# A change to a kernel

A Trainium2 kernel in Tile for eight cores. Each change is traced through the code before it is run; then its result is given, and at the end why.

## The reference

~~~python
import math
import jax, jax.numpy as jnp
from jax import lax
import numpy as np
D_MODEL = 2048
BATCH = 1
SEQ = 512
DEPTH = 1
CHUNK = 64
LEFT_CHUNKS = 8
BAND = LEFT_CHUNKS + 1
N_HEADS = 16
HEAD_DIM = 64
ATTN_WIDTH = N_HEADS * HEAD_DIM
MAX_REL = 128
POOL_WINDOWS = (2, 4, 8, 16)
N_POOL_GROUPS = len(POOL_WINDOWS)
POOL_WIDTH = D_MODEL // 2
POOL_GROUP = POOL_WIDTH // N_POOL_GROUPS
IN_WIDTH = 3 * ATTN_WIDTH + POOL_WIDTH + 2 * D_MODEL
D_FF = ((8 * D_MODEL + 3 * 256 - 1) // (3 * 256)) * 256
EPS = 1e-6
NEG_INF = -1e30
kernel_name = "hybrid_chunk_attn_pool_gated_block"
def rms_norm(x, g):
    xf = x.astype(jnp.float32)
    y = xf * lax.rsqrt(jnp.mean(xf * xf, axis=-1, keepdims=True) + EPS)
    return (y * g.astype(jnp.float32)).astype(x.dtype)
def chunked_rel_attention(q, k, v, rel_bias):
    B, S, _ = q.shape
    nc = S // CHUNK
    qc = q.reshape(B, nc, CHUNK, N_HEADS, HEAD_DIM)
    pad = ((0, 0), (LEFT_CHUNKS * CHUNK, 0), (0, 0))
    kp = jnp.pad(k, pad).reshape(B, nc + LEFT_CHUNKS, CHUNK, N_HEADS, HEAD_DIM)
    vp = jnp.pad(v, pad).reshape(B, nc + LEFT_CHUNKS, CHUNK, N_HEADS, HEAD_DIM)
    band_idx = jnp.arange(nc)[:, None] + jnp.arange(BAND)[None, :]
    kb = kp[:, band_idx].reshape(B, nc, BAND * CHUNK, N_HEADS, HEAD_DIM)
    vb = vp[:, band_idx].reshape(B, nc, BAND * CHUNK, N_HEADS, HEAD_DIM)
    scale = 1.0 / math.sqrt(HEAD_DIM)
    s = jnp.einsum('bnihd,bnjhd->bhnij', qc, kb).astype(jnp.float32) * scale
    i = jnp.arange(CHUNK)
    j = jnp.arange(BAND * CHUNK)
    dist = LEFT_CHUNKS * CHUNK + i[:, None] - j[None, :]
    rel_idx = jnp.clip(dist, -MAX_REL, MAX_REL) + MAX_REL
    bias = rel_bias.astype(jnp.float32)[:, rel_idx]
    key_pos = (jnp.arange(nc)[:, None] - LEFT_CHUNKS) * CHUNK + j[None, :]
    valid = key_pos >= 0
    s = s + bias[None, :, None]
    s = jnp.where(valid[None, None, :, None, :], s, NEG_INF)
    p = jax.nn.softmax(s, axis=-1).astype(v.dtype)
    o = jnp.einsum('bhnij,bnjhd->bnihd', p, vb)
    return o.reshape(B, S, ATTN_WIDTH)
def multiscale_pool(u, pool_w, pool_scale):
    B, S, _ = u.shape
    uf = u.astype(jnp.float32)
    cs = jnp.concatenate([jnp.zeros((B, 1, POOL_WIDTH), jnp.float32),
                          jnp.cumsum(uf, axis=1)], axis=1)
    t = jnp.arange(S)
    outs = []
    for g, w in enumerate(POOL_WINDOWS):
        sl = slice(g * POOL_GROUP, (g + 1) * POOL_GROUP)
        lo = jnp.maximum(t + 1 - w, 0)
        cnt = (t + 1 - lo).astype(jnp.float32)[None, :, None]
        mean = (cs[:, 1:, sl] - cs[:, lo, sl]) / cnt
        outs.append(mean - uf[..., sl])
    d = jnp.stack(outs, axis=2).astype(u.dtype)
    y = jnp.einsum('bsgc,gce->bsge', d, pool_w).reshape(B, S, POOL_WIDTH)
    return y * pool_scale
def swiglu(h, w_gate_up, w_down):
    gu = h @ w_gate_up
    gate, up = gu[..., :D_FF], gu[..., D_FF:]
    return (jax.nn.silu(gate) * up) @ w_down
def setup_float32(seed: int = 0) -> dict:
    key = jax.random.key(0)
    ks = jax.random.split(key, 16)
    f32 = jnp.float32
    def nrm(k, shape, fan_in):
        return jax.random.normal(k, shape, f32) * (fan_in ** -0.5)
    def gain(k, shape):
        return 1.0 + 0.02 * jax.random.normal(k, shape, f32)
    return {
        "x": jax.random.normal(ks[0], (BATCH, SEQ, D_MODEL), f32),
        "norm_mix": gain(ks[1], (DEPTH, D_MODEL)),
        "w_in": nrm(ks[2], (DEPTH, D_MODEL, IN_WIDTH), D_MODEL),
        "rel_bias": 0.1 * jax.random.normal(ks[3], (DEPTH, N_HEADS, 2 * MAX_REL + 1), f32),
        "pool_w": nrm(ks[4], (DEPTH, N_POOL_GROUPS, POOL_GROUP, POOL_GROUP), POOL_GROUP),
        "pool_scale": gain(ks[5], (DEPTH, POOL_WIDTH)),
        "w_branch_a": nrm(ks[6], (DEPTH, ATTN_WIDTH, D_MODEL), ATTN_WIDTH),
        "w_branch_b": nrm(ks[7], (DEPTH, POOL_WIDTH, D_MODEL), POOL_WIDTH),
        "w_out": nrm(ks[8], (DEPTH, D_MODEL, D_MODEL), D_MODEL),
        "norm_ffn": gain(ks[9], (DEPTH, D_MODEL)),
        "w_gate_up": nrm(ks[10], (DEPTH, D_MODEL, 2 * D_FF), D_MODEL),
        "w_down": nrm(ks[11], (DEPTH, D_FF, D_MODEL), D_FF),
        "norm_final": gain(ks[12], (D_MODEL,)),
    }
def reference_float32(x, norm_mix, w_in, rel_bias, pool_w, pool_scale, w_branch_a, w_branch_b,
              w_out, norm_ffn, w_gate_up, w_down, norm_final):
    a0 = 3 * ATTN_WIDTH
    a1 = a0 + POOL_WIDTH
    a2 = a1 + D_MODEL
    for l in range(DEPTH):
        h = rms_norm(x, norm_mix[l])
        z = h @ w_in[l]
        q = z[..., :ATTN_WIDTH]
        k = z[..., ATTN_WIDTH:2 * ATTN_WIDTH]
        v = z[..., 2 * ATTN_WIDTH:a0]
        u = z[..., a0:a1]
        gate_a = jax.nn.sigmoid(z[..., a1:a2])
        gate_b = jax.nn.sigmoid(z[..., a2:])
        y_a = chunked_rel_attention(q, k, v, rel_bias[l])
        y_b = multiscale_pool(u, pool_w[l], pool_scale[l])
        merged = gate_a * (y_a @ w_branch_a[l]) + gate_b * (y_b @ w_branch_b[l])
        x = x + merged @ w_out[l]
        x = x + swiglu(rms_norm(x, norm_ffn[l]), w_gate_up[l], w_down[l])
    return rms_norm(x, norm_final)
_drawn_inputs = setup_float32
def setup_float32(seed=0):
    import zlib
    import numpy as np
    out = dict(_drawn_inputs(seed))
    spreads = {}
    factors = {'norm_mix': 5.199,
     'rel_bias': 8.0,
     'pool_scale': 5.705,
     'norm_ffn': 14.193,
     'norm_final': 8.448}
    for name, (base, spread) in spreads.items():
        noise = np.random.default_rng([zlib.crc32(name.encode()), seed]).standard_normal(out[name].shape)
        drawn = base * np.exp(spread * noise) if base else spread * noise
        out[name] = __import__('jax').numpy.asarray(drawn.astype(out[name].dtype))
    for name, factor in factors.items():
        out[name] = (out[name] * factor).astype(out[name].dtype)
    return out
def setup_inputs():
    return {k: jnp.asarray(v).astype(jnp.bfloat16) for k, v in setup_float32(0).items()}
def reference(**inputs):
    out = reference_float32(**{k: v.astype(jnp.float32) for k, v in inputs.items()})
    return jax.tree.map(lambda v: v.astype(jnp.bfloat16), out)
~~~

## The kernel

This version passes the check below. Parts that the changes do not touch are left out, as marked.

~~~python
import math
from contextlib import ExitStack
import ml_dtypes
import numpy as np
import concourse.bass as bass
import concourse.tile as tile
from concourse import mybir
BF = mybir.dt.bfloat16
F32 = mybir.dt.float32
I32 = mybir.dt.int32
ACT = mybir.ActivationFunctionType
ALU = mybir.AluOpType
AX = mybir.AxisListType
ALL = ("core_a", "core_b", "hbm")
GROUPS = [list(range(8))]
D = 2048
S = 512
FF = 5632
FFC = 704
EPS = 1e-6
def input_shard_spec():
    return {
        "w_branch_a": (None, None, ALL),
        "w_branch_b": (None, None, ALL),
        "w_out": (None, None, ALL),
        "w_down": (None, None, ALL),
    }
# ... lines 28 to 40 left out
def kernel(tc, ins, outs):
# ... lines 42 to 47 left out
    pid = nc.partition_id(engines=[mybir.EngineType.SP])
    es = ExitStack()
    with es:
# ... lines 51 to 53 left out
        sp = es.enter_context(tc.sbuf_pool(name="sp", bufs=2))
        ps = es.enter_context(tc.psum_pool(name="ps", bufs=1))
        def mm_ps(nm="mm"):
            return ps.tile([128, 512], F32, tag="mm", bufs=6, name=nm)
        def tr_ps(nm="tr"):
            return ps.tile([128, 1024], BF, tag="tr", bufs=2, name=nm)
        anti_t = cp.tile([128, 128], BF, name="anti")
        anti = anti_t[:]
        ones_t = cp.tile([128, 2], BF, name="ones")
        ones = ones_t[:, 0:1]
        ident_t = cp.tile([128, 128], BF, name="ident")
# ... lines 65 to 68 left out
        wa = wp.tile([128, 8, 256], BF, name="wa")
        wc = wp.tile([128, 8, 256], BF, name="wc")
        wo = wp.tile([128, 16, 256], BF, name="wo")
        wgu = wp.tile([128, 16, 2 * FFC], BF, name="wgu")
        mall = [rp.tile([128, 8, 520], BF, name=f"mall{h}") for h in range(2)]
        xall = [rp.tile([128, 8, 516], BF, name=f"xall{h}") for h in range(2)]
        yall = xall
        ypay = [rp.tile([128, 512], BF, name=f"ypay{h}") for h in range(2)]
        mpay = [rp.tile([128, 512], BF, name=f"mpay{h}") for h in range(2)]
        xpay = [rp.tile([128, 516], BF, name=f"xpay{h}") for h in range(2)]
        Rb = cp.tile([128, 512], F32, name="Rb")
        R2b = cp.tile([128, 512], F32, name="R2b")
        rcol = cp.tile([128, 4], F32, name="rcol")
        tg = cp.tile([128, 2, 4, 256], BF, name="tg")
        x1 = [cp.tile([128, 2, 256], BF, name=f"x1_{h}") for h in range(2)]
        aT = [cp.tile([128, 6, 256], BF, name=f"aT{h}") for h in range(2)]
        gv = cp.tile([16, 128], BF, name="gv")
        gv2 = cp.tile([10, 128], BF, name="gv2")
        gT = cp.tile([128, 26], F32, name="gT")
        gfin = cp.tile([128, 256], BF, name="gfin")
        gmix, psc, gffn = gT[:, 0:16], gT[:, 16:24], gT[:, 24:26]
        mhalf = cp.tile([128, 2], F32, name="mhalf")
# ... lines 91 to 95 left out
        warm = cp.tile([128, 512], BF, name="warm")
        nc.vector.memset(warm[:], 1.0)
        s1 = es.enter_context(ExitStack())
        s1p = s1.enter_context(tc.sbuf_pool(name="s1p", bufs=1))
        xT = s1p.tile([128, 16, 512], BF, name="xT")
        win = s1p.tile([128, 16, 1024], BF, name="win")
        qk = s1p.tile([128, 2, 512], BF, name="qk")
        vu = s1p.tile([128, 4, 256], BF, name="vu")
        han = s1p.tile([128, 2, 2, 128], BF, name="han")
        band = s1p.tile([128, 3, 128], BF, name="band")
        pwT = s1p.tile([128, 2, 1024], BF, name="pwT")
        xo = cp.tile([128, 2, 512], BF, name="xo")
        rbx = ypay[1][0:2, :]
        rfar = s1p.tile([2, 1], F32, name="rfar")
        sqj = wc[:].rearrange("p k n -> p (k n)")
        xr = [s1p.tile([128, 2048], BF, name=f"xr{t}", tag="xr", bufs=2) for t in range(4)]
        wb = s1p.tile([128, 8, 256], BF, name="wb")
        dp = es.enter_context(tc.tile_pool(name="dp", bufs=1, space=bass.MemoryType.DRAM))
        rbd = dp.tile([2, 512], BF, name="rbd")
        ld = nc.sync.dma_start
        lda = nc.scalar.dma_start
        def wcols(k0, n, ks=slice(0, 16)):
            return w_in[128 * ks.start:128 * ks.stop, bass.ds(pid * n + k0, n)].rearrange("(k p) n -> p k n", p=128)
        def loads_a():
            lda(out=gv[:], in_=ins["norm_mix"][0].rearrange("(k p) -> k p", p=128))
            for c in (0, 1024):
                ld(out=xr[0][:, c:c + 1024], in_=x[0:128, c:c + 1024])
            ld(out=xr[1][:], in_=x[128:256, :])
            ld(out=rbx[:, 0:257], in_=rb[bass.ds(pid * 2, 2), :])
            for k in range(0, 16, 4):
                ld(out=win[:, k:k + 4, 512:768], in_=wcols(4096, 256, slice(k, k + 4)))
            for k in range(0, 16, 8):
                ld(out=win[:, k:k + 8, 768:1024], in_=wcols(6144, 256, slice(k, k + 8)))
        def loads_b():
            nc.vector.tensor_copy(rfar[:], rbx[:, 256:257])
            nc.vector.tensor_scalar(rbx[:, 0:257], rbx[:, 0:257], rfar[:], 8.0, op0=ALU.subtract, op1=ALU.mult)
            nc.vector.memset(rbx[:, 257:512], 0.0)
            ld(out=rbd[:], in_=rbx)
            ld(out=win[:, :, 0:128], in_=wcols(0, 128))
            src = rbd[0:1, 1:129]
            for h in range(2):
                ld(out=han[:, h], in_=bass.AP(tensor=src.tensor, offset=src.offset + 512 * h, ap=[[1, 128], [128, 2], [1, 128]]))
            for k in range(0, 16, 8):
                ld(out=win[:, k:k + 8, 128:256], in_=wcols(1024, 128, slice(k, k + 8)))
            for b in range(2):
                nc.sync.dma_start_transpose(out=xT[:, 8 * b:8 * b + 8, 256:512], in_=x[256:512, 1024 * b:1024 * b + 1024])
            for n, c0 in enumerate((2048, 3072)):
                ld(out=win[:, :, 256 + n * 128:384 + n * 128], in_=wcols(c0, 128))
            ld(out=xr[2][:], in_=x[256:384, :])
            ld(out=xr[3][:], in_=x[384:512, :])
            ld(out=band[:], in_=band_d[bass.ds((pid // 2) * 128, 128), :].rearrange("p (a t) -> p a t", a=3))
            ld(out=wb[:], in_=ins["w_branch_b"][0].rearrange("(k p) n -> p k n", p=128))
            nc.sync.dma_start_transpose(out=pwT[:], in_=ins["pool_w"][0].rearrange("g c e -> (g c) e"))
            nc.sync.dma_start_transpose(out=xo[:], in_=x[:, bass.ds(pid * 256, 256)])
            ld(out=gv2[0:8, :], in_=ins["pool_scale"][0].rearrange("(k p) -> k p", p=128))
            ld(out=gv2[8:10, :], in_=ins["norm_ffn"][0, bass.ds(pid * 256, 256)].rearrange("(k p) -> k p", p=128))
            ld(out=wa[:], in_=ins["w_branch_a"][0].rearrange("(k p) n -> p k n", p=128))
        wguv = ins["w_gate_up"][0]
        def load_gu(pieces):
            for c0, f0, w, k0, k1 in pieces:
                nc.gpsimd.memset(wgu[0:1, k0:k0 + 1, c0:c0 + 1], 0.0)
            for c0, f0, w, k0, k1 in pieces:
                ld(out=wgu[:, k0:k1, c0:c0 + w],
                   in_=wguv[k0 * 128:k1 * 128, bass.ds(pid * FFC + f0, w)].rearrange("(k p) n -> p k n", p=128))
        GA = [(0, 0, 704, k, k + 4) for k in range(0, 16, 4)]
        UP = [(768, FF, 640, k, k + 4) for k in range(0, 16, 4)]
        UL = [(704, FF + 640, 64, 0, 16)]
        mm = nc.tensor.matmul
        def rstd(dst, ss):
            nc.vector.tensor_scalar(dst, ss, 1.0 / D, EPS, op0=ALU.mult, op1=ALU.add)
            nc.gpsimd.tensor_tensor(dst, dst, mhalf[:, 0:dst.shape[-1]], ALU.pow)
        def rows_rep(cols):
            rxs = []
            for c in cols:
                hi = sp.tile([128, 128], BF, name="rxh", bufs=4)
                lo = sp.tile([128, 128], BF, name="rxl", bufs=4)
                nc.vector.tensor_copy(hi[:], c.to_broadcast([128, 128]))
                nc.vector.tensor_tensor(lo[:], c.to_broadcast([128, 128]), hi[:], ALU.subtract)
                rxs.append((hi, lo))
            return rxs
        def rows_bcast(dst, rxs):
            p = mm_ps("rbc")
            for i, (hi, lo) in enumerate(rxs):
                for n, rx in enumerate((hi, lo)):
                    mm(p[:, 128 * i:128 * (i + 1)], lhsT=rx[:], rhs=ident, start=(n == 0), stop=(n == 1))
            nc.vector.tensor_copy(dst, p[:, 0:256])
        def bc3(ap2, n):
            return ap2.unsqueeze(1).to_broadcast([128, n, ap2.shape[-1]])
        def warmup():
            p = mm_ps("warm")
            for _ in range(7):
                mm(p[:], lhsT=warm[:, 0:128], rhs=warm[:], start=True, stop=True)
        def gains(c0, gv):
            n = gv.shape[0]
            p = tr_ps("gtr")
            nc.tensor.transpose(p[:, 0:n], gv[:], ident[0:n, 0:n])
            nc.vector.tensor_copy(gT[:, c0:c0 + n], p[:, 0:n])
        def xpose(t, b):
            p = ps.tile([128, 1024], BF, tag="mm", bufs=6, name="xtr")
            for j in range(8):
                k = 8 * b + j
                nc.tensor.transpose(p[:, 128 * j:128 * (j + 1)], xr[t][:, 128 * k:128 * (k + 1)], ident)
            return p
        def xpose_dve(p, t, b, j):
            k = 8 * b + j
            g = gmix[:, k:k + 4].unsqueeze(2).to_broadcast([128, 4, 128])
            nc.vector.tensor_tensor(xT[:, k:k + 4, 128 * t:128 * (t + 1)],
                                    p[:, 128 * j:128 * j + 512].rearrange("p (k t) -> p k t", k=4), g, ALU.mult)
        def xpose_act(p, t, b):
            for j in range(8):
                k = 8 * b + j
                nc.scalar.activation(xT[:, k, 128 * t:128 * (t + 1)], p[:, 128 * j:128 * j + 128], ACT.Copy,
                                     scale=gmix[:, k:k + 1])
        def xstat(t):
            ss = sp.tile([128, 1], F32, name="ss", bufs=4)
            nc.scalar.activation(sqj, xr[t][:], ACT.Square, accum_out=ss[:])
            return ss
        def xstat_dve(t, i, s2):
            xv = xr[t][:, 1024 * i:1024 * i + 1024]
            nc.vector.scalar_tensor_tensor(aT[i][:, 0:4, :].rearrange("p j t -> p (j t)"), xv, 1.0, xv,
                                           op0=ALU.mult, op1=ALU.mult, accum_out=s2[:, i:i + 1])
            if i == 1:
                nc.vector.tensor_tensor(s2[:, 0:1], s2[:, 0:1], s2[:, 1:2], ALU.add)
        def rcols(t, ss):
            rstd(rcol[:, t:t + 1], ss[:, 0:1])
        def rb_half(hf):
            rows_bcast(Rb[:, 256 * hf:256 * hf + 256], rows_rep([rcol[:, 2 * hf + i:2 * hf + i + 1] for i in range(2)]))
        def proj(p, hf, c0, m, ks=range(16)):
            tk = slice(256 * hf, 256 * hf + 256)
            for k in ks:
                mm(p[:, 256 * m:256 * m + 256], lhsT=win[:, k, c0 + 128 * m:c0 + 128 * m + 128], rhs=xT[:, k, tk],
                   start=(k == 0), stop=(k == 15))
        def qk_evac(p, hf):
            tk = slice(256 * hf, 256 * hf + 256)
            if hf == 1:
                for m in range(2):
                    nc.vector.tensor_tensor(qk[:, m, tk], p[m][:, 0:256], Rb[:, tk], ALU.mult)
                return
            nc.vector.tensor_tensor(qk[:, :, tk], p[:].rearrange("p (m t) -> p m t", m=2), bc3(Rb[:, tk], 2), ALU.mult)
        def vu_mm(t, ks=range(16), p=None):
            p = p or mm_ps("vup")
            for k in ks:
                mm(p[:, 0:256], lhsT=xT[:, k, 128 * t:128 * t + 128], rhs=win[:, k, 256:512], start=(k == 0), stop=(k == 15))
            if ks[-1] == 15:
                nc.scalar.activation(vu[:, t, :], p[:, 0:256], ACT.Copy, scale=rcol[:, t:t + 1])
            return p
        def gate_mm(hf, ab, m, ks=range(16), p=None):
            p = p or mm_ps("gp")
            tk = slice(256 * hf, 256 * hf + 256)
            for k in ks:
                c0 = 512 + 256 * ab + 128 * m
                mm(p[:, 0:256], lhsT=win[:, k, c0:c0 + 128], rhs=xT[:, k, tk], start=(k == 0), stop=(k == 15))
            return p
        def gate_evac(p, hf, ab, m):
            z = sp.tile([128, 256], F32, name="zg0", tag="zf")
            nc.vector.tensor_tensor(z[:], p[:, 0:256], Rb[:, 256 * hf:256 * hf + 256], ALU.mult)
            nc.scalar.activation(tg[:, hf, 2 * ab + m, :], z[:], ACT.Tanh, scale=0.5)
        Ps, PTs = {}, {}
        def scores(t):
            scores_b(t, scores_a(t))
        def scores_a(t):
            P = Ps[t] = s1p.tile([128, 2, 512], BF, name="P", bufs=2)
            nk = 128 * (t + 1)
            sps, sms = [], []
            for h in range(2):
                s = mm_ps("sp")
                sps.append(s)
                hp = slice(64 * h, 64 * h + 64)
                mm(s[:, 0:nk], lhsT=qk[hp, 0, 128 * t:128 * t + 128], rhs=qk[hp, 1, 0:nk], start=True, stop=False)
            for h in range(2):
                s = sps[h]
                if t >= 1:
                    mm(s[:, nk - 256:nk - 128], lhsT=han[:, h, 1, :], rhs=anti, start=False, stop=False)
                mm(s[:, nk - 128:nk], lhsT=han[:, h, 0, :], rhs=anti, start=False, stop=True)
                mx = sp.tile([128, 1], F32, name="mx")
                nc.vector.tensor_reduce(mx[:], s[:, 0:nk], AX.X, ALU.max)
                nb = sp.tile([128, 1], F32, name="nb")
                nc.vector.tensor_scalar(nb[:], mx[:], -0.125, None, op0=ALU.mult)
                sm = sp.tile([128, 1], F32, name="sm", bufs=4)
                nc.scalar.activation(P[:, h, 0:nk], s[:, 0:nk], ACT.Exp, bias=nb[:], scale=0.125, accum_out=sm[:])
                sms.append(sm)
            return sms
        def scores_b(t, sms):
            P = Ps[t]
            nk = 128 * (t + 1)
            for h in range(2):
                rs = sp.tile([128, 1], F32, name="rs")
                nc.vector.reciprocal(rs[:], sms[h][:])
                nc.vector.tensor_scalar(P[:, h, 0:nk], P[:, h, 0:nk], rs[:], None, op0=ALU.mult)
        def ptrans(t):
            P = Ps[t]
            nk = 128 * (t + 1)
            pt = tr_ps("ptr")
            for h in range(2):
                for j in range(t + 1):
                    nc.tensor.transpose(pt[:, 512 * h + 128 * j:512 * h + 128 * j + 128], P[:, h, 128 * j:128 * j + 128], ident)
            PT = PTs[t] = s1p.tile([128, 2, 512], BF, name="PT", bufs=2)
            nc.vector.tensor_copy(PT[:, :, 0:nk], pt[:].rearrange("p (h k) -> p h k", h=2)[:, :, 0:nk])
        def y_ps():
            return mm_ps("yp"), ps.tile([128, 512], F32, tag="tr", bufs=2, name="yq")
        def pv(yp, t):
            PT = PTs[t]
            ya, yb = yp
            c = slice(128 * (t % 2), 128 * (t % 2) + 128)
            cu = slice(256 + c.start, 256 + c.stop)
            mm(ya[:, cu], lhsT=vu[:, t, 128:256], rhs=band[:, 0 if t == 0 else 1, :], start=True, stop=(t == 0))
            if t >= 1:
                mm(ya[:, cu], lhsT=vu[:, t - 1, 128:256], rhs=band[:, 2, :], start=False, stop=True)
            for j in range(t + 1):
                for h, y in enumerate((ya, yb)):
                    mm(y[64 * h:64 * h + 64, c], lhsT=vu[:, j, 64 * h:64 * h + 64],
                       rhs=PT[:, h, 128 * j:128 * j + 128], start=(j == 0), stop=(j == t))
        def y_evac(yp, hf):
            ya, yb = yp
            nc.scalar.activation(ypay[hf][0:64, :], ya[0:64, :], ACT.Copy)
            nc.vector.tensor_copy(ypay[hf][64:128, 0:256], yb[64:128, 0:256])
            nc.scalar.activation(ypay[hf][64:128, 256:512], ya[64:128, 256:512], ACT.Copy)
        def fold_scale(ks):
            for k in ks:
                if k < 5:
                    nc.vector.tensor_scalar(wb[:, k, :], wb[:, k, :], psc[:, k:k + 1], None, op0=ALU.mult)
                else:
                    nc.scalar.activation(wb[:, k, :], wb[:, k, :], ACT.Copy, scale=psc[:, k:k + 1])
        def gain_half(hf, b):
            tk = slice(256 * hf, 256 * hf + 256)
            for k in range(8 * b, 8 * b + 8):
                nc.vector.tensor_scalar(xT[:, k, tk], xT[:, k, tk], gmix[:, k:k + 1], None, op0=ALU.mult)
        def fold_mm(g):
            p = mm_ps("wcp")
            for a in range(2):
                for e in range(2):
                    mm(p[:, 256 * a:256 * a + 256], lhsT=pwT[:, e, 256 * g + 128 * a:256 * g + 128 * a + 128],
                       rhs=wb[:, 2 * g + e, :], start=(e == 0), stop=(e == 1))
            nc.scalar.activation(wc[:, 2 * g:2 * g + 2, :], p[:].rearrange("p (a n) -> p a n", a=2), ACT.Copy)
        def merge(hf, ms=(0, 1)):
            for m in ms:
                pa, pb = mm_ps("pa"), mm_ps("pb")
                for k in range(8):
                    mm(pa[:, 0:256], lhsT=wa[:, k, 128 * m:128 * m + 128], rhs=yall[hf][:, k, 0:256], start=(k == 0), stop=(k == 7))
                for k in range(8):
                    mm(pb[:, 0:256], lhsT=wc[:, k, 128 * m:128 * m + 128], rhs=yall[hf][:, k, 256:512], start=(k == 0), stop=(k == 7))
                t1 = sp.tile([128, 256], F32, name="t1", tag="zf")
                t2 = sp.tile([128, 256], F32, name="t2", tag="zf")
                nc.vector.scalar_tensor_tensor(t1[:], tg[:, hf, m, :], 1.0, pa[:, 0:256], op0=ALU.add, op1=ALU.mult)
                nc.vector.scalar_tensor_tensor(t2[:], tg[:, hf, 2 + m, :], 1.0, pb[:, 0:256], op0=ALU.add, op1=ALU.mult)
                nc.vector.tensor_tensor(mpay[hf][:, 256 * m:256 * m + 256], t1[:], t2[:], ALU.add)
        def wout(hf):
            sq = sp.tile([128, 2, 256], BF, name="sq1", bufs=1)
            for m in range(2):
                p = mm_ps("op")
                for k in range(16):
                    mm(p[:, 0:256], lhsT=wo[:, k, 128 * m:128 * m + 128],
                       rhs=mall[hf][:, k // 2, 256 * (k % 2):256 * (k % 2) + 256], start=(k == 0), stop=(k == 15))
                z = sp.tile([128, 256], F32, name="zx", tag="zf")
                nc.vector.scalar_tensor_tensor(z[:], p[:, 0:256], 0.5, xo[:, m, 256 * hf:256 * hf + 256], op0=ALU.mult, op1=ALU.add)
                nc.scalar.activation(sq[:, m, :], z[:], ACT.Square)
                nc.vector.tensor_scalar(xpay[hf][:, 256 * m:256 * m + 256], z[:], gffn[:, m:m + 1], None, op0=ALU.mult)
                nc.vector.tensor_copy(x1[hf][:, m, :], z[:])
            return sq
        def x_stats(hf, sq):
            p = mm_ps("ssp")
            for i in range(2):
                for m in range(2):
                    mm(p[:, i:i + 1], lhsT=sq[:, m, 128 * i:128 * i + 128], rhs=ones, start=(m == 0), stop=(m == 1))
            nc.vector.tensor_copy(xpay[hf][:, 512:516].bitcast(F32), p[:, 0:2])
        def ffn_rows(hf):
            ss = sp.tile([128, 2], F32, name="ss2")
            nc.vector.tensor_reduce(ss[:], xall[hf][:, :, 512:516].bitcast(F32).rearrange("p r t -> p t r"), AX.X, ALU.add)
            r2 = sp.tile([128, 2], F32, name="r2")
            rstd(r2[:], ss[:])
            return rows_rep([r2[:, i:i + 1] for i in range(2)])
        def ffn_bcast(hf, r2):
            rows_bcast(R2b[:, 256 * hf:256 * hf + 256], r2)
        def gu_mm(hf, p, c, c0):
            for k in range(16):
                mm(p[:, c:c + 256], lhsT=wgu[:, k, c0:c0 + 128], rhs=xall[hf][:, k // 2, 256 * (k % 2):256 * (k % 2) + 256],
                   start=(k == 0), stop=(k == 15))
        def gu_last_mm(hf):
            p = mm_ps("gup")
            gu_mm(hf, p, 0, 640)
            return p
        def gu_last_evac(hf, p):
            tk = slice(256 * hf, 256 * hf + 256)
            z = sp.tile([128, 256], F32, name="zf5", tag="zf")
            nc.vector.tensor_tensor(z[:], p[:, 0:256], R2b[:, tk], ALU.mult)
            s = sp.tile([128, 256], F32, name="sf5", tag="sf")
            nc.scalar.activation(s[64:128, :], z[0:64, :], ACT.Silu)
            nc.vector.tensor_tensor(aT[hf][64:128, 5, :], s[64:128, :], z[64:128, :], ALU.mult)
        def gu_part(hf, j, p, gu):
            gu_mm(hf, p, 256 * gu, gu * 768 + 128 * j)
        def gu_tile_mm(hf, j):
            p = mm_ps("gup")
            for gu in range(2):
                gu_part(hf, j, p, gu)
            return p
        def gu_tile_evac(hf, j, p):
            tk = slice(256 * hf, 256 * hf + 256)
            z = sp.tile([128, 2, 256], F32, name="zf")
            nc.vector.tensor_tensor(z[:], p[:].rearrange("p (m t) -> p m t", m=2), bc3(R2b[:, tk], 2), ALU.mult)
            s = sp.tile([128, 256], F32, name="sf")
            nc.scalar.activation(s[:], z[:, 0, :], ACT.Silu)
            nc.vector.tensor_tensor(aT[hf][:, j, :], s[:], z[:, 1, :], ALU.mult)
        def gu_tile(hf, j):
            gu_tile_evac(hf, j, gu_tile_mm(hf, j))
        MAN = {mybir.EngineType.PE, mybir.EngineType.Pool, mybir.EngineType.Activation, mybir.EngineType.SP}
        with tc.manual_schedule(engines=MAN | {mybir.EngineType.DVE}):
            nc.scalar.activation(mpay[0][:, 0:1], warm[:, 0:1], ACT.Copy)
            loads_a()
            warmup()
            gains(0, gv)
            px = {}
            for t in range(2):
# ... lines 408 to 411 left out
                    xpose_dve(px[t, 0], t, 0, j)
            for t in range(2):
                xpose_act(px[t, 1], t, 1)
            loads_b()
            for t in range(2):
                rcols(t, xstat(t))
            gp = []
            for ab in range(2):
                pp = [mm_ps("gp") for m in range(2)]
                ks = 4 if ab == 0 else 8
                for k in range(0, 16, ks):
                    for m in range(2):
                        for kk in range(k, k + ks):
                            c0 = 512 + 256 * ab + 128 * m
                            mm(pp[m][:, 0:256], lhsT=win[:, kk, c0:c0 + 128], rhs=xT[:, kk, 0:256], start=(kk == 0), stop=(kk == 15))
                gp.append(pp)
            rb_half(0)
            for ab in range(2):
                for m in range(2):
                    gate_evac(gp[ab][m], 0, ab, m)
            for h in range(2):
                nc.vector.memset(han[0:64, h, 0, 0:64], -1e30)
            p = mm_ps("qkp")
            for m in range(2):
                proj(p, 0, 0, m)
            gain_half(1, 0)
            qk_evac(p, 0)
            gain_half(1, 1)
            pqk = [mm_ps("qkp") for m in range(2)]
            for b in range(2):
                for k in range(8 * b, 8 * b + 8):
                    for m in range(2):
                        mm(pqk[m][:, 0:256], lhsT=win[:, k, 128 * m:128 * m + 128], rhs=xT[:, k, 256:512], start=(k == 0), stop=(k == 15))
                if b == 0:
                    scores(0)
                    scores(1)
        with tc.collective(replica_groups=GROUPS, sems=6,
                           shared_outs=[b[:] for b in (*mall, *xall)]) as cc:
            def bcast(i, dst, src, c0, c1):
                return cc.remote_dma_broadcast_einops(dst[:, :, c0:c1].bitcast(I32), src[:, c0:c1].bitcast(I32), remote_sem=cc.sems[i],
                                                      repeat="R p f -> S p R f")
            def landed(i, inc, dst):
                cc.wait_inc(cc.sems[i], inc, acquire=[dst[:]])
            with tc.manual_schedule(engines=MAN | {mybir.EngineType.DVE}):
                pg = [gate_mm(1, 0, m) for m in range(2)]
                ss2 = xstat(2)
                ss3 = sp.tile([128, 2], F32, name="ss3", bufs=1)
                vu_mm(0)
                ptrans(0)
                xstat_dve(3, 0, ss3)
                rcols(2, ss2)
                vu1 = vu_mm(1, range(8))
                ptrans(1)
                xstat_dve(3, 1, ss3)
                rcols(3, ss3)
                vu_mm(1, range(8, 16), vu1)
                yp = y_ps()
                pv(yp, 0)
                pv(yp, 1)
                y_evac(yp, 0)
                rr = rows_rep([rcol[:, i:i + 1] for i in (2, 3)])
                gains(16, gv2)
                inc = bcast(0, yall[0], ypay[0], 0, 512)
                landed(0, inc, yall[0])
                nc.gpsimd.memset(wo[0:1, 0:1, 0:1], 0.0)
                ld(out=wo[:], in_=ins["w_out"][0].rearrange("(k p) n -> p k n", p=128))
                load_gu(UL + GA[:1])
                vu_mm(2)
                rows_bcast(Rb[:, 256:512], rr)
                fold_scale((0, 1, 5, 6, 7))
                qk_evac(pqk, 1)
                vu_mm(3)
                fold_scale((2, 3, 4))
                for m in range(2):
                    gate_evac(pg[m], 1, 0, m)
                scores(2)
                for g in range(4):
                    fold_mm(g)
                sms = scores_a(3)
                merge(0, (0,))
                scores_b(3, sms)
                inc = bcast(2, mall[0], mpay[0], 0, 256)
                merge(0, (1,))
                inc += bcast(2, mall[0], mpay[0], 256, 512)
                landed(2, inc, mall[0])
                load_gu(GA[1:3])
                p = gate_mm(1, 1, 0, range(7))
                ptrans(2)
                p = gate_mm(1, 1, 0, range(7, 16), p)
# ... lines 501 to 508 left out
                sq = wout(0)
                inc = bcast(4, xall[0], xpay[0], 0, 256)
                p = gate_mm(1, 1, 1, range(9))
                x_stats(0, sq)
# ... lines 513 to 521 left out
                landed(3, inc, mall[1])
                load_gu(UP[1:])
                ld(out=gfin[:], in_=ins["norm_final"][bass.ds(pid * 256, 256)].unsqueeze(0).to_broadcast([128, 256]))
                s1.close()
                s2p = es.enter_context(tc.sbuf_pool(name="s2p", bufs=1, reuse_waits="tile"))
                wdn = s2p.tile([128, 44, 256], BF, name="wdn")
                actall = [s2p.tile([128, 8, 1280], BF, name=f"actall{h}") for h in range(2)]
                hx = [s2p.tile([128, 8, 256], BF, name=f"hx{h}") for h in range(2)]
                xfp = [s2p.tile([128, 260], BF, name=f"xfp{t}") for t in range(4)]
                xw = [258, 258, 258, 260]
                xf = [mall[t % 2][:, :, 258 * (t // 2):258 * (t // 2) + xw[t]] for t in range(4)]
                r2 = ffn_rows(0)
                pl = gu_last_mm(0)
                pg = [mm_ps("gup") for j in range(2)]
                for j in range(2):
                    gu_part(0, j, pg[j], 0)
                ffn_bcast(0, r2)
                gu_last_evac(0, pl)
                sq = wout(1)
                gu_part(0, 0, pg[0], 1)
                gu_tile_evac(0, 0, pg[0])
                x_stats(1, sq)
                inc = bcast(5, xall[1], xpay[1], 0, 516)
                landed(5, inc, xall[1])
                nc.gpsimd.memset(wdn[0:1, 0:41:8, 0:1], 0.0)
                nc.gpsimd.memset(wdn[64:65, 40:41, 0:1], 0.0)
                wdv = ins["w_down"][0]
                wd5 = wdv.rearrange("(c r) n -> r c n", c=8)
                for j in range(5):
                    ld(out=wdn[:, 8 * j:8 * j + 8, :], in_=wd5[128 * j:128 * j + 128, :, :])
                for e in range(2):
                    ld(out=wdn[64 * e:64 * e + 64, 40:44, :], in_=wd5[640:704, e::2, :])
                gu_part(0, 1, pg[1], 1)
                gu_tile_evac(0, 1, pg[1])
        def down_mm(t, c0, w):
            hf, i = t // 2, t % 2
            p = mm_ps("dn")
            tk = slice(128 * i, 128 * i + 128)
            for j in range(6):
                for c in range(8 if j < 5 else 4):
                    if j < 5:
                        lt = actall[hf][:, c, 256 * j + 128 * i:256 * j + 128 * i + 128]
                    else:
                        lt = hx[hf][:, 2 * c, tk]
                    mm(p[:, 0:w], lhsT=lt, rhs=wdn[:, 8 * j + c, c0:c0 + w], start=(j == 0 and c == 0), stop=(j == 5 and c == 3))
                if j == 0:
                    for m in range(2):
                        a, b = max(c0, 128 * m), min(c0 + w, 128 * m + 128)
                        if a < b:
                            mm(p[:, a - c0:b - c0], lhsT=x1[hf][:, m, tk], rhs=ident[:, a - 128 * m:b - 128 * m], start=False, stop=False)
            return p
        def down_evac(t, p, c0, w, s, eps):
            ss = xfp[t][:, s:s + 2].bitcast(F32)
            x2 = s2p.tile([128, 256], F32, name="x2", bufs=2)
            sj = s2p.tile([128, 256], BF, name="sqf", bufs=2)
            nc.vector.tensor_copy(x2[:, 0:w], p[:, 0:w])
            nc.vector.tensor_tensor(xfp[t][:, c0:c0 + w], p[:, 0:w], gfin[:, c0:c0 + w], ALU.mult)
            nc.vector.scalar_tensor_tensor(sj[:, 0:w], x2[:, 0:w], 1.0 / D, x2[:, 0:w], op0=ALU.mult, op1=ALU.mult, accum_out=ss)
            if eps:
                nc.vector.tensor_scalar(ss, ss, EPS / 8, None, op0=ALU.add)
        with tc.collective(replica_groups=GROUPS, sems=8,
                           shared_outs=[b[:] for b in (*actall, *hx, *mall)]) as cc:
            def send_act(hf, i):
                return cc.remote_dma_broadcast_einops(actall[hf][:, :, 512 * i:min(512 * i + 512, 1280)],
                                                      aT[hf][:, 2 * i:min(2 * i + 2, 5), :].rearrange("p j t -> p (j t)"),
                                                      remote_sem=cc.sems[hf], repeat="R p f -> S p R f")
            def send_last(hf):
                inc = cc.remote_dma_broadcast_einops(hx[hf][0:64, :, :], aT[hf][64:128, 5, :], remote_sem=cc.sems[2 + hf],
                                                     repeat="R p f -> S p R f")
                cc.wait_inc(cc.sems[2 + hf], inc, acquire=[hx[hf][:]])
                ld(out=hx[hf][64:128, 0::2, :], in_=hx[hf][0:64, 1::2, :])
            def send(t, c0, c1, acc=0):
                inc = cc.remote_dma_broadcast_einops(xf[t][:, :, c0:c1].bitcast(I32), xfp[t][:, c0:c1].bitcast(I32), remote_sem=cc.sems[4 + t],
                                                     repeat="R p f -> S p R f")
                if c1 == xw[t]:
                    cc.wait_inc(cc.sems[4 + t], inc + acc, acquire=[xf[t]])
                return inc
            def token_scale(t):
                r = sp.tile([128, 1], F32, name="rf")
                nc.vector.tensor_reduce(r[:], xf[t][:, :, 256:xw[t]].bitcast(F32), AX.XY, ALU.add)
                nc.vector.reciprocal(r[:], r[:])
                nc.scalar.activation(r[:], r[:], ACT.Sqrt)
                return r
            def store(t, r):
                o = xall[t % 2][:].rearrange("p r n -> p (r n)")[:, 2048 * (t // 2):2048 * (t // 2) + 2048]
                r0 = 0
                for i, n in enumerate((2, 2, 2, 2) if t == 3 else (4, 4)):
                    oh = o[:, 256 * r0:256 * (r0 + n)]
                    nc.vector.tensor_scalar(oh.rearrange("p (r n) -> p r n", r=n), xf[t][:, r0:r0 + n, 0:256], r[:], None, op0=ALU.mult)
                    (nc.sync, nc.scalar)[i % 2].dma_start(out=out[128 * t:128 * t + 128, 256 * r0:256 * (r0 + n)], in_=oh)
                    r0 += n
            with tc.manual_schedule(engines=MAN):
                send_last(0)
                inc = send_act(0, 0)
                for j in (2, 3):
                    gu_tile(0, j)
                r2 = ffn_rows(1)
                inc += send_act(0, 1)
                gu_tile(0, 4)
                inc += send_act(0, 2)
                cc.wait_inc(cc.sems[0], inc, acquire=[actall[0][:]])
                pl = gu_last_mm(1)
                ffn_bcast(1, r2)
                gu_last_evac(1, pl)
                send_last(1)
                inc = 0
                for i in range(3):
                    for j in range(2 * i, min(2 * i + 2, 5)):
                        gu_tile(1, j)
                    inc += send_act(1, i)
                cc.wait_inc(cc.sems[1], inc, acquire=[actall[1][:]])
            with tc.manual_schedule(engines={mybir.EngineType.PE, mybir.EngineType.Pool, mybir.EngineType.DVE,
# ... lines 634 to 651 left out
~~~

## The check

Each version is built for the chip and then run in the instruction-level simulator with its race detector on. The run must end, and the outputs must be finite and agree with the reference within bounds. A version can fail by a data race, a semaphore race, a deadlock, NaN or inf, wrong values, a read of memory that it has not written, or a refusal by the build. The simulator fills memory that was never written with NaN and refuses most reads of bytes that still belong to an earlier tile. Tile gives a tile its slot at its first write; tiles of one tag take their slots in the order in which the code first writes them, while other ready work may be reordered; a deadlock over slots is found when the kernel is built.

## Change 1, to the kernel above

~~~diff
--- before.py
+++ after.py
@@ -108,7 +108,10 @@
         rbx = ypay[1][0:2, :]
         rfar = s1p.tile([2, 1], F32, name="rfar")
         sqj = wc[:].rearrange("p k n -> p (k n)")
-        xr = [s1p.tile([128, 2048], BF, name=f"xr{t}", tag="xr", bufs=2) for t in range(4)]
+        xrr = s1p.tile([128, 2, 2048], BF, name="xrr")
+        xr = [xrr[:, t, :] for t in range(2)]
+        raw = xrr[:].rearrange("p b (k t) -> p (b k) t", k=8)
+        sqT = (wc, wa)
         wb = s1p.tile([128, 8, 256], BF, name="wb")
         dp = es.enter_context(tc.tile_pool(name="dp", bufs=1, space=bass.MemoryType.DRAM))
         rbd = dp.tile([2, 512], BF, name="rbd")
@@ -120,7 +123,7 @@
             lda(out=gv[:], in_=ins["norm_mix"][0].rearrange("(k p) -> k p", p=128))
             for c in (0, 1024):
                 ld(out=xr[0][:, c:c + 1024], in_=x[0:128, c:c + 1024])
-            ld(out=xr[1][:], in_=x[128:256, :])
+            ld(out=xr[1], in_=x[128:256, :])
             ld(out=rbx[:, 0:257], in_=rb[bass.ds(pid * 2, 2), :])
             for k in range(0, 16, 4):
                 ld(out=win[:, k:k + 4, 512:768], in_=wcols(4096, 256, slice(k, k + 4)))
@@ -138,18 +141,15 @@
             for k in range(0, 16, 8):
                 ld(out=win[:, k:k + 8, 128:256], in_=wcols(1024, 128, slice(k, k + 8)))
             for b in range(2):
-                nc.sync.dma_start_transpose(out=xT[:, 8 * b:8 * b + 8, 256:512], in_=x[256:512, 1024 * b:1024 * b + 1024])
+                nc.sync.dma_start_transpose(out=raw[:, 8 * b:8 * b + 8, :], in_=x[256:512, 1024 * b:1024 * b + 1024])
             for n, c0 in enumerate((2048, 3072)):
                 ld(out=win[:, :, 256 + n * 128:384 + n * 128], in_=wcols(c0, 128))
-            ld(out=xr[2][:], in_=x[256:384, :])
-            ld(out=xr[3][:], in_=x[384:512, :])
+            ld(out=gv2[0:8, :], in_=ins["pool_scale"][0].rearrange("(k p) -> k p", p=128))
+            ld(out=gv2[8:10, :], in_=ins["norm_ffn"][0, bass.ds(pid * 256, 256)].rearrange("(k p) -> k p", p=128))
             ld(out=band[:], in_=band_d[bass.ds((pid // 2) * 128, 128), :].rearrange("p (a t) -> p a t", a=3))
-            ld(out=wb[:], in_=ins["w_branch_b"][0].rearrange("(k p) n -> p k n", p=128))
             nc.sync.dma_start_transpose(out=pwT[:], in_=ins["pool_w"][0].rearrange("g c e -> (g c) e"))
             nc.sync.dma_start_transpose(out=xo[:], in_=x[:, bass.ds(pid * 256, 256)])
-            ld(out=gv2[0:8, :], in_=ins["pool_scale"][0].rearrange("(k p) -> k p", p=128))
-            ld(out=gv2[8:10, :], in_=ins["norm_ffn"][0, bass.ds(pid * 256, 256)].rearrange("(k p) -> k p", p=128))
-            ld(out=wa[:], in_=ins["w_branch_a"][0].rearrange("(k p) n -> p k n", p=128))
+            ld(out=wb[:], in_=ins["w_branch_b"][0].rearrange("(k p) n -> p k n", p=128))
         wguv = ins["w_gate_up"][0]
         def load_gu(pieces):
             for c0, f0, w, k0, k1 in pieces:
@@ -158,8 +158,7 @@
                 ld(out=wgu[:, k0:k1, c0:c0 + w],
                    in_=wguv[k0 * 128:k1 * 128, bass.ds(pid * FFC + f0, w)].rearrange("(k p) n -> p k n", p=128))
         GA = [(0, 0, 704, k, k + 4) for k in range(0, 16, 4)]
-        UP = [(768, FF, 640, k, k + 4) for k in range(0, 16, 4)]
-        UL = [(704, FF + 640, 64, 0, 16)]
+        UP = [(704, FF, 704, k, k + 4) for k in range(0, 16, 4)]
         mm = nc.tensor.matmul
         def rstd(dst, ss):
             nc.vector.tensor_scalar(dst, ss, 1.0 / D, EPS, op0=ALU.mult, op1=ALU.add)
@@ -208,16 +207,18 @@
                                      scale=gmix[:, k:k + 1])
         def xstat(t):
             ss = sp.tile([128, 1], F32, name="ss", bufs=4)
-            nc.scalar.activation(sqj, xr[t][:], ACT.Square, accum_out=ss[:])
+            nc.scalar.activation(sqj, xr[t], ACT.Square, accum_out=ss[:])
             return ss
-        def xstat_dve(t, i, s2):
-            xv = xr[t][:, 1024 * i:1024 * i + 1024]
-            nc.vector.scalar_tensor_tensor(aT[i][:, 0:4, :].rearrange("p j t -> p (j t)"), xv, 1.0, xv,
-                                           op0=ALU.mult, op1=ALU.mult, accum_out=s2[:, i:i + 1])
-            if i == 1:
-                nc.vector.tensor_tensor(s2[:, 0:1], s2[:, 0:1], s2[:, 1:2], ALU.add)
+        def squares(b):
+            nc.scalar.activation(sqT[b][:], raw[:, 8 * b:8 * b + 8, :], ACT.Square)
+        def stats_mm():
+            p = mm_ps("st")
+            for i in range(2):
+                for k in range(16):
+                    mm(p[:, i:i + 1], lhsT=sqT[k // 8][:, k % 8, 128 * i:128 * i + 128], rhs=ones, start=(k == 0), stop=(k == 15))
+            return p
         def rcols(t, ss):
-            rstd(rcol[:, t:t + 1], ss[:, 0:1])
+            rstd(rcol[:, t:t + ss.shape[-1]], ss)
         def rb_half(hf):
             rows_bcast(Rb[:, 256 * hf:256 * hf + 256], rows_rep([rcol[:, 2 * hf + i:2 * hf + i + 1] for i in range(2)]))
         def proj(p, hf, c0, m, ks=range(16)):
@@ -319,7 +320,7 @@
         def gain_half(hf, b):
             tk = slice(256 * hf, 256 * hf + 256)
             for k in range(8 * b, 8 * b + 8):
-                nc.vector.tensor_scalar(xT[:, k, tk], xT[:, k, tk], gmix[:, k:k + 1], None, op0=ALU.mult)
+                nc.vector.tensor_scalar(xT[:, k, tk], raw[:, k, :], gmix[:, k:k + 1], None, op0=ALU.mult)
         def fold_mm(g):
             p = mm_ps("wcp")
             for a in range(2):
@@ -371,18 +372,23 @@
                 mm(p[:, c:c + 256], lhsT=wgu[:, k, c0:c0 + 128], rhs=xall[hf][:, k // 2, 256 * (k % 2):256 * (k % 2) + 256],
                    start=(k == 0), stop=(k == 15))
         def gu_last_mm(hf):
-            p = mm_ps("gup")
-            gu_mm(hf, p, 0, 640)
-            return p
-        def gu_last_evac(hf, p):
+            pp = [mm_ps("gup") for a in range(2)]
+            for k in range(16):
+                for a in range(2):
+                    mm(pp[a][64 * a:64 * a + 64, 0:256], lhsT=wgu[:, k, FFC * a + 640:FFC * a + 704],
+                       rhs=xall[hf][:, k // 2, 256 * (k % 2):256 * (k % 2) + 256], start=(k == 0), stop=(k == 15))
+            return pp
+        def gu_last_evac(hf, pp):
             tk = slice(256 * hf, 256 * hf + 256)
             z = sp.tile([128, 256], F32, name="zf5", tag="zf")
-            nc.vector.tensor_tensor(z[:], p[:, 0:256], R2b[:, tk], ALU.mult)
+            for a in range(2):
+                r = slice(64 * a, 64 * a + 64)
+                nc.vector.tensor_tensor(z[r, :], pp[a][r, 0:256], R2b[r, tk], ALU.mult)
             s = sp.tile([128, 256], F32, name="sf5", tag="sf")
             nc.scalar.activation(s[64:128, :], z[0:64, :], ACT.Silu)
             nc.vector.tensor_tensor(aT[hf][64:128, 5, :], s[64:128, :], z[64:128, :], ALU.mult)
         def gu_part(hf, j, p, gu):
-            gu_mm(hf, p, 256 * gu, gu * 768 + 128 * j)
+            gu_mm(hf, p, 256 * gu, gu * FFC + 128 * j)
         def gu_tile_mm(hf, j):
             p = mm_ps("gup")
             for gu in range(2):
@@ -412,9 +418,10 @@
                     xpose_dve(px[t, 0], t, 0, j)
             for t in range(2):
                 xpose_act(px[t, 1], t, 1)
+            ss = [xstat(t) for t in range(2)]
             loads_b()
             for t in range(2):
-                rcols(t, xstat(t))
+                rcols(t, ss[t][:])
             gp = []
             for ab in range(2):
                 pp = [mm_ps("gp") for m in range(2)]
@@ -435,7 +442,9 @@
             for m in range(2):
                 proj(p, 0, 0, m)
             gain_half(1, 0)
+            squares(0)
             qk_evac(p, 0)
+            squares(1)
             gain_half(1, 1)
             pqk = [mm_ps("qkp") for m in range(2)]
             for b in range(2):
@@ -444,7 +453,12 @@
                         mm(pqk[m][:, 0:256], lhsT=win[:, k, 128 * m:128 * m + 128], rhs=xT[:, k, 256:512], start=(k == 0), stop=(k == 15))
                 if b == 0:
                     scores(0)
-                    scores(1)
+                    sms = scores_a(1)
+            pst = stats_mm()
+            ld(out=wa[:], in_=ins["w_branch_a"][0].rearrange("(k p) n -> p k n", p=128))
+            rcols(2, pst[:, 0:2])
+            scores_b(1, sms)
+            rr = rows_rep([rcol[:, i:i + 1] for i in (2, 3)])
         with tc.collective(replica_groups=GROUPS, sems=6,
                            shared_outs=[b[:] for b in (*mall, *xall)]) as cc:
             def bcast(i, dst, src, c0, c1):
@@ -454,36 +468,29 @@
                 cc.wait_inc(cc.sems[i], inc, acquire=[dst[:]])
             with tc.manual_schedule(engines=MAN | {mybir.EngineType.DVE}):
                 pg = [gate_mm(1, 0, m) for m in range(2)]
-                ss2 = xstat(2)
-                ss3 = sp.tile([128, 2], F32, name="ss3", bufs=1)
                 vu_mm(0)
                 ptrans(0)
-                xstat_dve(3, 0, ss3)
-                rcols(2, ss2)
                 vu1 = vu_mm(1, range(8))
                 ptrans(1)
-                xstat_dve(3, 1, ss3)
-                rcols(3, ss3)
+                rows_bcast(Rb[:, 256:512], rr)
                 vu_mm(1, range(8, 16), vu1)
+                qk_evac(pqk, 1)
+                gains(16, gv2)
+                vu2 = vu_mm(2, range(5))
                 yp = y_ps()
                 pv(yp, 0)
                 pv(yp, 1)
                 y_evac(yp, 0)
-                rr = rows_rep([rcol[:, i:i + 1] for i in (2, 3)])
-                gains(16, gv2)
                 inc = bcast(0, yall[0], ypay[0], 0, 512)
                 landed(0, inc, yall[0])
                 nc.gpsimd.memset(wo[0:1, 0:1, 0:1], 0.0)
                 ld(out=wo[:], in_=ins["w_out"][0].rearrange("(k p) n -> p k n", p=128))
-                load_gu(UL + GA[:1])
-                vu_mm(2)
-                rows_bcast(Rb[:, 256:512], rr)
-                fold_scale((0, 1, 5, 6, 7))
-                qk_evac(pqk, 1)
-                vu_mm(3)
-                fold_scale((2, 3, 4))
+                load_gu(GA[:2])
                 for m in range(2):
                     gate_evac(pg[m], 1, 0, m)
+                fold_scale(range(8))
+                vu_mm(2, range(5, 16), vu2)
+                vu_mm(3)
                 scores(2)
                 for g in range(4):
                     fold_mm(g)
@@ -494,7 +501,7 @@
                 merge(0, (1,))
                 inc += bcast(2, mall[0], mpay[0], 256, 512)
                 landed(2, inc, mall[0])
-                load_gu(GA[1:3])
+                load_gu(GA[2:3])
                 p = gate_mm(1, 1, 0, range(7))
                 ptrans(2)
                 p = gate_mm(1, 1, 0, range(7, 16), p)
@@ -531,12 +538,10 @@
                 xw = [258, 258, 258, 260]
                 xf = [mall[t % 2][:, :, 258 * (t // 2):258 * (t // 2) + xw[t]] for t in range(4)]
                 r2 = ffn_rows(0)
-                pl = gu_last_mm(0)
-                pg = [mm_ps("gup") for j in range(2)]
-                for j in range(2):
+                pg = [mm_ps("gup") for j in range(3)]
+                for j in range(3):
                     gu_part(0, j, pg[j], 0)
                 ffn_bcast(0, r2)
-                gu_last_evac(0, pl)
                 sq = wout(1)
                 gu_part(0, 0, pg[0], 1)
                 gu_tile_evac(0, 0, pg[0])
@@ -551,8 +556,9 @@
                     ld(out=wdn[:, 8 * j:8 * j + 8, :], in_=wd5[128 * j:128 * j + 128, :, :])
                 for e in range(2):
                     ld(out=wdn[64 * e:64 * e + 64, 40:44, :], in_=wd5[640:704, e::2, :])
-                gu_part(0, 1, pg[1], 1)
-                gu_tile_evac(0, 1, pg[1])
+                for j in range(1, 3):
+                    gu_part(0, j, pg[j], 1)
+                    gu_tile_evac(0, j, pg[j])
         def down_mm(t, c0, w):
             hf, i = t // 2, t % 2
             p = mm_ps("dn")
@@ -611,10 +617,10 @@
                     (nc.sync, nc.scalar)[i % 2].dma_start(out=out[128 * t:128 * t + 128, 256 * r0:256 * (r0 + n)], in_=oh)
                     r0 += n
             with tc.manual_schedule(engines=MAN):
+                inc = send_act(0, 0)
+                gu_last_evac(0, gu_last_mm(0))
                 send_last(0)
-                inc = send_act(0, 0)
-                for j in (2, 3):
-                    gu_tile(0, j)
+                gu_tile(0, 3)
                 r2 = ffn_rows(1)
                 inc += send_act(0, 1)
                 gu_tile(0, 4)
~~~

### Trace

1. Hunks in order.
 - Tiles: `xr` becomes two slices of one `xrr` [128,2,2048]; `raw` views the same bytes as [128,16,256]; `sqT = (wc, wa)`.
 - `loads_a`: operand form only.
 - `loads_b`: transposes of rows 256:512 land in `raw`, the `gv2` loads move earlier, `wb` moves last, the `wa` load leaves.
 - `UP` covers columns 704:1408; `UL` goes.
 - Statistics: `xstat_dve` goes; `squares`, `stats_mm` and a wider `rcols` come.
 - `gain_half` reads `raw` and writes `xT`.
 - `gu_last_mm`/`gu_last_evac` use two PSUM tiles; `gu_part` uses offset FFC.
 - First block: `xstat` precedes `loads_b`; squares, stats, the `wa` load, `rcols`, `scores_b(1)` and `rr` are placed.
 - First collective: `rows_bcast`, `qk_evac`, `gains`, the split `vu_mm(2)`, `load_gu` and `fold_scale` are reordered.
 - FFN: `pg` has three tiles; the second collective starts with `send_act(0, 0)`, then the last gate/up piece.

2. Are the views right? `"p b (k t) -> p (b k) t"` with k=8 gives t=256. The b step is 2048 elements and k spans 8·256=2048, so b and k merge into one step of 256, count 16. `raw[:, 8*b:8*b+8, :]` is exactly `xrr[:, b, :]`. The source block is 256 by 1024, so its transpose is 8 blocks of [128,256], as before. Size is 2·2048·2 = 8192 bytes against two 4096-byte slots: no growth.

3. Can the transposes overwrite token rows 0:256 too early? Readers of `xr[0]`, `xr[1]` are the PE transposes in `xpose` (called in lines partly left out, before `xpose_act`) and `ss = [xstat(t) for t in range(2)]`. All are traced before `loads_b()`, so Tile records write-after-read edges. Had `xstat` stayed inside the later loop it would have read transposed data; the hoist closes that. SP waits there on ACT and PE, whose work needs only `loads_a` data, so no cycle forms.

4. Who writes `xT[:, k, 256:512]` now? `gain_half(1, 0)` and `(1, 1)` for k=0..15, before the `pqk` matmuls. Nothing else reads that half earlier: the gate matmuls use 0:256, and `proj(p, 0, ...)` uses 0:256.

5. Do `wc` and `wa` as scratch collide? `xstat` writes `sqj` (`wc`) on ACT, then `squares(0)` writes `wc` and `squares(1)` writes `wa`, each [128,8,256], matching `raw[:, 8b:8b+8, :]`. `stats_mm` reads them with k//8 = 0 for k=0..7 and 1 for 8..15. `ld(out=wa[:])` follows `stats_mm` in the trace, so it waits for PE. SP stalls there, but everything that PE needs for `stats_mm` (raw, win 0:256, han) was queued on SP before. `fold_mm` overwrites `wc` later still.

6. Is the statistic right? Output [128 tokens,1] for i=0, then i=1, contracting 128 features over k=16: the sum of x² per token, from `raw` before gain. The second group's `start` clears the bank's bits, but column 0's group has already stopped, and the Trainium skill's PSUM page says only bits are cleared, not data. `rcols(2, pst[:, 0:2])` writes `rcol[:, 2:4]`: VectorE reads PSUM, then GpSimd pow works on SBUF `rcol` with `mhalf[:, 0:2]`; it never touches PSUM. Squares rounded to bf16 give an averaged relative error far below bf16 output precision.

7. Slots of `mm` (6). `pqk` holds two, `scores(0)` and `scores_a(1)` four; `pst` waits for the first `Exp`, which is on ACT behind `squares(1)`, itself dependent only on the raw load. `pst` frees at `rcols`. In the collective: `pqk` 2 + `pg` 2 are held; `vu_mm(0)` 1, freed by its ACT evacuation; `vu1` 1 and `rbc` 1 make six. `rbc` frees on DVE, whose queue before it holds only the two PT copies. `vu1` ends and `qk_evac(pqk, 1)` frees two. Then `pg` 2, `vu2`, `yp` make four. `gate_evac` frees `pg` before the rest. No cycle.

8. Slots of `tr` (2): ptrans 0, ptrans 1, `gtr`, `yq`. `gtr` waits for PT copy 0, `yq` for copy 1; both copies precede on DVE. `gv2` is loaded ahead of `band`, so `gains` has its input; `psc` precedes `fold_scale(range(8))`.

9. Split `vu_mm(2)`: range(5) has k=0 with `start`; its last is 4, so no evacuation. range(5,16) ends at 15 and evacuates with `rcol[:, 2:3]`. Groups in between lie in other banks, so the open accumulation keeps its bits.

10. `sms` and `rr` cross code: `sm` bufs=4 holds t=0 and t=1 pairs; `rxh`/`rxl` bufs=4 hold `rb_half(0)` and `rr`. `Rb[:, 256:512]` is written before `qk_evac(pqk, 1)` and before `gate_evac(pg[m], 1, 0, m)`.

11. `wgu` columns: gate 0:704, up 704:1408. `gu_part` with gu=1, j=4 reads 1344-128=1216 … precisely 704+512=1216 to 1344. The last piece reads 640:704 and 1344:1408. All come from `GA` and `UP`; source offset pid·704 for `GA`, `FF` + pid·704 for `UP`. GA[:2] and GA[2:3] replace GA[:1] and GA[1:3], together the same three pieces; the fourth and `UP[:1]` fall in left-out lines.

12. `gu_last_mm`: outputs at partitions 0:64 and 64:128 of two banks, 64 weight columns each. The skill's tensor page allows an output start of 64 as a column tile. The evacuation reads only `pp[a][r]`, fills both halves of `z`, and multiplies by `R2b[r, tk]` on the same partitions. `s[64:128]` from `z[0:64]` pairs gate with up. No unwritten PSUM is read.

13. `pg` of three: 3 held, plus `rbc`, two `op`, `ssp`, all evacuated by DVE in the same order; six suffice. `start` for columns 256:512 comes after the first group stopped. aT[0] tiles: 0, then 1 and 2 before the second collective; `send_act(0, 0)` sends 0,1; `gu_tile(0, 3)` precedes `send_act(0, 1)` with 2,3; tile 4 precedes `send_act(0, 2)`.

14. Could the reordered sends confuse waits? `send_act` uses `sems[0]`, `send_last` `sems[2]`, with its own local `inc`; the outer `inc` still sums three sends before `wait_inc(cc.sems[0], ...)`. Each core reaches `send_last(0)` without needing Pool work queued behind its wait, since R2b's first half is already made. `actall` is in `shared_outs`, like `hx`.

15. Weighing: no fault stands. The riskiest access is the transposing DMA into `raw` over live token rows, closed by `ss = [xstat(t) for t in range(2)]` standing before `loads_b()`. The remaining risk lies in slot order and left-out lines. The forecast is that the version passes.

Verdict before the run: it passes the check (chance of passing: 82 in 100).

### Result

The version passed the check.

## Why change 1 passed

A near version gave wrong values:

~~~text
AssertionError: relative error 1.391152e+00 > 2e-2
assert 1.3911518425274652 < 0.02
~~~

From that version to this one:

~~~diff
--- before.py
+++ after.py
@@ -151,5 +151,4 @@
             nc.sync.dma_start_transpose(out=xo[:], in_=x[:, bass.ds(pid * 256, 256)])
             ld(out=wb[:], in_=ins["w_branch_b"][0].rearrange("(k p) n -> p k n", p=128))
-            ld(out=wa[:], in_=ins["w_branch_a"][0].rearrange("(k p) n -> p k n", p=128))
         wguv = ins["w_gate_up"][0]
         def load_gu(pieces):
@@ -420,7 +419,8 @@
             for t in range(2):
                 xpose_act(px[t, 1], t, 1)
+            ss = [xstat(t) for t in range(2)]
             loads_b()
             for t in range(2):
-                rcols(t, xstat(t)[:])
+                rcols(t, ss[t][:])
             gp = []
             for ab in range(2):
@@ -456,4 +456,5 @@
                     sms = scores_a(1)
             pst = stats_mm()
+            ld(out=wa[:], in_=ins["w_branch_a"][0].rearrange("(k p) n -> p k n", p=128))
             rcols(2, pst[:, 0:2])
             scores_b(1, sms)
~~~

The riskiest place is memory that changes meaning midway: `raw` overlays the token rows `xr`, and `wa` serves as scratch for squares before it holds `w_branch_a`. Tile orders accesses by the order in which the code traces them, so the text order decides who reads what.

In the near version `rcols(t, xstat(t)[:])` stands after `loads_b()`. The transposes of rows 256:512 into `raw` are then traced first, and `xstat` squares transposed data. `rcol[:, 0:2]` is wrong, and with it `Rb[:, 0:256]` and the scales of `vu` for the first two token tiles.

Its `wa` load also stands in `loads_b`, ahead of `squares(1)`, which writes the whole of `wa`. `merge` then multiplies by squares of x instead of the branch weights. Either fault yields finite, ordered, wrong numbers. By size it is the `wa` fault that fits the relative error 1.39: squares of x average about 1, where the branch weights have a spread of about 1/32. The misplaced `xstat` still sums 2048 squares of unit-normal x in each partition, so it moves `rcol` by only a few per cent. The message does not split the error, and no run with one fault alone is shown.

Here `ss = [xstat(t) for t in range(2)]` precedes `loads_b()`, and `ld(out=wa[:], ...)` follows `stats_mm()`. The transposes must wait for the old readers and the weights land after the last scratch read.

On a chip. No chip run of this version is shown, and a pass in the simulator leaves that open.

The trace in hindsight. The forecast was right. Steps 3 and 5 decided it: step 3 names the misplaced `xstat` exactly, and step 5 the `wa` load after `stats_mm`, though not the wrong weights that an earlier load would leave.

Step 7 holds at "`pst` waits for the first `Exp`": `qkp` for the first half, two `pqk` and two tiles of `scores(0)` are followed by two of `scores_a(1)`, so the seventh tile after `p` is `pst`; with `p` freed by `qk_evac(p, 0)`, the six slots hold `pqk` and four score tiles, and the wait stands. Step 14 is loose at "Pool work queued behind its wait": `cc.wait_inc` as called here only declares the count and holds no engine, so no Pool work queues behind it; this core's later accesses of `hx[0]` wait for the count. Its conclusion stands.

Steps 3 and 11 partly rested on left-out lines; the pass settles their doubts, and the slot order of steps 7 and 8, for the checker.

To carry over. When a change reuses a buffer under a second name or as scratch, list every reader and writer of those bytes in code order and check that each old reader is traced before the new writer, and each final load after the last scratch use.
